# A change to a kernel

A Trainium2 kernel in Tile for eight cores. Each change is traced through the code before it is run; then its result is given, and at the end why.

## The inputs

From the reference program:

~~~python
D_MODEL = 1024
BATCH = 1
SEQ = 512
DEPTH = 2
D_MIX = D_MODEL
SSD_WIDTH = D_MIX // 2
SSD_HEADDIM = 64
SSD_HEADS = SSD_WIDTH // SSD_HEADDIM
SSD_GROUPS = 2
SSD_HEADS_PER_GROUP = SSD_HEADS // SSD_GROUPS
SSD_STATE = 128
SSD_XBC = SSD_WIDTH + 2 * SSD_GROUPS * SSD_STATE
CONV_WIDTH = 4
CHUNK = 128
ATTN_WIDTH = D_MIX - SSD_WIDTH
DIFF_HEAD_DIM = 64
DIFF_HEADS = ATTN_WIDTH // (2 * DIFF_HEAD_DIM)
DIFF_V_DIM = 2 * DIFF_HEAD_DIM
ATTN_QK = DIFF_HEADS * 2 * DIFF_HEAD_DIM
ATTN_V = DIFF_HEADS * DIFF_V_DIM
Q_BLOCK = 128
ROPE_THETA = 10000.0
D_FF = -(-(8 * D_MODEL) // (3 * 256)) * 256
IN_SPLITS = (SSD_WIDTH, SSD_XBC, SSD_HEADS, ATTN_QK, ATTN_QK, ATTN_V)
D_IN_PROJ = SSD_WIDTH + SSD_XBC + SSD_HEADS + 2 * ATTN_QK + ATTN_V
ALPHA = (2 * DEPTH) ** 0.25
BETA = (8 * DEPTH) ** -0.25
N_MOD = 6
EPS = 1e-5
kernel_name = 'hymba_ssd_diffattn_deepnorm_adaln'
_drawn_inputs = setup_float32
def setup_float32(seed: int = 0) -> dict:
    key = jax.random.key(0)
    ks = jax.random.split(key, 22)
    f32 = jnp.float32
    L = DEPTH
    def nrm(k, shape, scale):
        return jax.random.normal(k, shape, f32) * scale
    x = nrm(ks[0], (BATCH, SEQ, D_MODEL), 1.0)
    c = nrm(ks[1], (BATCH, D_MODEL), 1.0)
    w_mod = nrm(ks[2], (L, D_MODEL, N_MOD * D_MODEL), 0.01)
    b_mod = nrm(ks[3], (L, N_MOD * D_MODEL), 0.01)
    w_in = nrm(ks[4], (L, D_MODEL, D_IN_PROJ), D_MODEL ** -0.5)
    conv_w = nrm(ks[5], (L, CONV_WIDTH, SSD_XBC), CONV_WIDTH ** -0.5)
    conv_b = nrm(ks[6], (L, SSD_XBC), 0.02)
    dt0 = jnp.exp(jax.random.uniform(ks[7], (L, SSD_HEADS), f32, math.log(1e-3), math.log(1e-1)))
    dt_bias = dt0 + jnp.log(-jnp.expm1(-dt0))
    a_log = jnp.log(jax.random.uniform(ks[8], (L, SSD_HEADS), f32, 1.0, 16.0))
    d_skip = 1.0 + nrm(ks[9], (L, SSD_HEADS), 0.02)
    ssd_norm_w = 1.0 + nrm(ks[10], (L, SSD_WIDTH), 0.02)
    lam_qk = nrm(ks[11], (L, 4, DIFF_HEAD_DIM), 0.1)
    attn_norm_w = 1.0 + nrm(ks[12], (L, DIFF_V_DIM), 0.02)
    w_out = nrm(ks[13], (L, D_MIX, D_MODEL), BETA * D_MIX ** -0.5)
    ln1_g = 1.0 + nrm(ks[14], (L, D_MODEL), 0.02)
    ln1_b = nrm(ks[15], (L, D_MODEL), 0.02)
    w_gate_up = nrm(ks[16], (L, D_MODEL, 2 * D_FF), D_MODEL ** -0.5)
    w_down = nrm(ks[17], (L, D_FF, D_MODEL), BETA * D_FF ** -0.5)
    ln2_g = 1.0 + nrm(ks[18], (L, D_MODEL), 0.02)
    ln2_b = nrm(ks[19], (L, D_MODEL), 0.02)
    return {'x': x, 'c': c, 'w_mod': w_mod, 'b_mod': b_mod, 'w_in': w_in,
            'conv_w': conv_w, 'conv_b': conv_b, 'dt_bias': dt_bias, 'a_log': a_log,
            'd_skip': d_skip, 'ssd_norm_w': ssd_norm_w, 'lam_qk': lam_qk,
            'attn_norm_w': attn_norm_w, 'w_out': w_out, 'ln1_g': ln1_g, 'ln1_b': ln1_b,
            'w_gate_up': w_gate_up, 'w_down': w_down, 'ln2_g': ln2_g, 'ln2_b': ln2_b}
def setup_float32(seed=0):
    import zlib
    import numpy as np
    out = dict(_drawn_inputs(seed))
    spreads = {}
    factors = {'b_mod': 3.553, 'conv_b': 5.262, 'd_skip': 8.0, 'ssd_norm_w': 8.0, 'attn_norm_w': 8.0}
    for name, (base, spread) in spreads.items():
        noise = np.random.default_rng([zlib.crc32(name.encode()), seed]).standard_normal(out[name].shape)
        drawn = base * np.exp(spread * noise) if base else spread * noise
        out[name] = __import__('jax').numpy.asarray(drawn.astype(out[name].dtype))
    for name, factor in factors.items():
        out[name] = (out[name] * factor).astype(out[name].dtype)
    return out
def setup_inputs():
    return {k: jnp.asarray(v).astype(jnp.bfloat16) for k, v in setup_float32(0).items()}
~~~

## The kernel

This version passes the check below. Parts that the changes do not touch are left out, as marked.

~~~python
import math
import numpy as np
import ml_dtypes
from concourse import mybir
import concourse.bass as bass
BF = mybir.dt.bfloat16
F32 = mybir.dt.float32
A = mybir.AluOpType
AF = mybir.ActivationFunctionType
AX = mybir.AxisListType
CH = [0, 3, 1, 2]
CK = [0, 1, 3, 2]
# ... lines 13 to 20 left out
def _consts():
# ... lines 22 to 36 left out
    cbf = np.concatenate([nmask, rot, cos, sin, es, tri, -tri], 1).astype(ml_dtypes.bfloat16)
# ... lines 38 to 64 left out
    return (ident.astype(ml_dtypes.bfloat16), cbf, cf, chalf.astype(ml_dtypes.bfloat16), cj)
def kernel(tc, ins, outs):
# ... lines 67 to 70 left out
    cbf_d = nc.inline_tensor(cbf_np, name="cbf_d")
    cf_d = nc.inline_tensor(cf_np, name="cf_d")
    ch_d = nc.inline_tensor(ch_np, name="ch_d")
    cj_d = nc.inline_tensor(cj_np, name="cj_d")
    ps_ = nc.sync.partition_id()
# ... lines 76 to 80 left out
    with tc.sbuf_pool(name="cst", bufs=1) as cst, tc.sbuf_pool(name="wts", bufs=1) as wts, \
            tc.sbuf_pool(name="xch", bufs=1) as xch, tc.sbuf_pool(name="wk", bufs=1) as wk, \
            tc.psum_pool(name="ps", bufs=8) as psp, tc.manual_schedule(engines={mybir.EngineType.Activation, mybir.EngineType.DVE, mybir.EngineType.PE, mybir.EngineType.Pool, mybir.EngineType.SP}):
        def bank(name, dt=F32):
            return psp.tile([128, 512 if dt == F32 else 1024], dt, name=name, tag="b")
# ... lines 86 to 94 left out
        xa = cst.tile([128, 4, 1024], BF, name="xa")
# ... lines 96 to 102 left out
        def wload(o, i, depth=0):
            d = nc.sync.dma_start(out=o, in_=i)
            if gate:
                tc.add_manual_dep(d.ins, gate.pop().ins.name, SYNC, reason="gate")
            if depth and len(chain) >= depth:
                tc.add_manual_dep(d.ins, chain[-depth].ins.name, SYNC, reason="pace")
            chain.append(d)
        def load_wm(l, piece, depth=0):
            lo, n = (0, 256) if piece == 0 else (2048, 512)
            t = wts.tile([128, 8, n], BF, name=f"wm{l}{piece}", tag=f"wm{piece}")
            src = ins["w_mod"][l].rearrange("(t p) d -> p t d", p=128)[:, :, lo:lo + 8 * n][:, :, bass.ds(ps_ * n, n)]
            k = 2 if piece == 0 else 4
            for i in range(k):
                w = 8 // k
                wload(t[:, i * w:(i + 1) * w], src[:, i * w:(i + 1) * w], depth)
            wm[l, piece] = t
        load_wm(0, 0)
        for t in range(2):
            wload(xa[:, t], ins["x"][0, t * 128:(t + 1) * 128, :])
        nc.gpsimd.dma_start(out=pkA[0:64, :], in_=ins["conv_w"].rearrange("l k (r p) -> (l k r) p", p=128))
        nc.gpsimd.dma_start(out=pkA[64:80, :], in_=ins["conv_b"].rearrange("l (r p) -> (l r) p", p=128))
        nc.gpsimd.dma_start(out=pkA[80:88, :], in_=ins["ssd_norm_w"].rearrange("l (r p) -> (l r) p", p=128))
        nc.gpsimd.dma_start(out=pkA[88:90, :], in_=ins["attn_norm_w"][:, :])
        hv = cst.tile([128, 3, 2, 4], BF, name="hv")
        def load_hv(i, nm):
            nc.gpsimd.dma_start(out=hv[:, i], in_=ins[nm].rearrange("l (g e) -> g l e", g=2)[bass.ds(pg_ // 4, 1)].squeeze(0).partition_broadcast(128))
        cjf = cst.tile([128, 81], F32, name="cjf")
        load_hv(0, "dt_bias")
        nc.gpsimd.dma_start(out=cjf[:], in_=cj_d[bass.ds(pg_ % 4, 1)].squeeze(0))
        trif_ = cst.tile([128, 128], F32, name="trif")
        trif = trif_[:]
        cf = cst.tile([128, 256], F32, name="cf")
        pairm, identa = cf[:, 0:128], cf[:, 128:256]
        cbf = cst.tile([128, 1664], BF, name="cbf")
        nmask, rotm = cbf[:, 0:128], cbf[:, 128:256]
        cosT, sinT = cbf[:, 256:768], cbf[:, 768:1280]
        esum = cbf[:, 1280:1408].rearrange("p (j c) -> p j c", j=2)
        trib, ntrib = cbf[:, 1408:1536], cbf[:, 1536:1664]
        chf = cst.tile([128, 1280], BF, name="chf")
        lamt = cst.tile([128, 2, 4, 64], BF, name="lamt")
        win = {}
        def load_bc(l, ws, depth=0):
            src = ins["w_in"][l].rearrange("(t p) d -> p t d", p=128)
            for i in range(2):
                for u in range(2):
                    wload(ws[:, 4 * u:4 * u + 4, 256 + 128 * i:384 + 128 * i],
                          src[:, 4 * u:4 * u + 4, 1024 + 256 * i:1280 + 256 * i][:, :, bass.ds((ps_ // 4) * 128, 128)], depth)
        def load_win(l, depth=0):
            src = ins["w_in"][l].rearrange("(t p) d -> p t d", p=128)
            g = ps_ // 4
            h = ps_ // 2
            ws = wts.tile([128, 8, 772], BF, name=f"ws{l}", tag="ws")
            wa = wts.tile([128, 8, 384], BF, name=f"wa{l}", tag="wa")
            def part(o, i):
                for u in range(2):
# ... lines 158 to 165 stand in the diff
            if l == 0:
                load_bc(l, ws)
            if l == 0:
# ... lines 169 to 179 stand in the diff
        def load_v(l):
            full = ins["w_in"][l].rearrange("(t p) d -> p t d", p=128)
            src = full[:, :, 1544 + 1024:1544 + 1536]
            for u in range(2):
                wload(win[l][0][:, 4 * u:4 * u + 4, 512:768], full[:, 4 * u:4 * u + 4, 0:512][:, :, bass.ds((ps_ // 4) * 256, 256)])
            for u in range(2):
                wload(win[l][1][:, 4 * u:4 * u + 4, 256:384], src[:, 4 * u:4 * u + 4, bass.ds((ps_ // 2) * 128, 128)])
        wo, wgu, wdn = {}, {}, {}
        def load_wo(l):
            t = wts.tile([128, 8, 1024], BF, name=f"wo{l}", tag="wo")
            src = ins["w_out"][l].rearrange("(t p) d -> p t d", p=128)
            for i in range(8):
                wload(t[:, i], src[:, i], 3)
            wo[l] = t
        def load_ffn(l, lo=0, hi=8):
            if lo == 0:
                wgu[l] = wts.tile([128, 8, 1408], BF, name=f"wgu{l}", tag="wgu")
            t = wgu[l]
            src = ins["w_gate_up"][l].rearrange("(t p) d -> p t d", p=128)
            for s in range(lo, hi):
                k = SL[s]
                wload(t[:, k, 0:704], src[:, k, 0:2816][:, bass.ds((ps_ % 4) * 704, 704)], 4)
                wload(t[:, k, 768:1408], src[:, k, 2816:5568][:, bass.ds((ps_ % 4) * 704, 640)], 4)
            if hi == 8:
                wload(t[:, :, 704:768], src[:, :, 3456:5632][:, :, bass.ds((ps_ % 4) * 704, 64)], 4)
        def load_dn(l):
            d = wts.tile([128, 6, 1024], BF, name=f"wdn{l}", tag="wdn")
            src = ins["w_down"][l].rearrange("(s r) d -> s r d", s=4)[bass.ds(ps_ % 4, 1)].squeeze(0)
            for i in range(6):
                n = 128 if i < 5 else 64
                wload(d[0:n, i], src[i * 128:i * 128 + n], 5)
            wdn[l] = d
        lnr = {}
        rows = {}
        for nm in ["ln1_g", "ln1_b", "ln2_g", "ln2_b"]:
            rows[nm] = cst.tile([128, 2, 512], BF, name=nm)
            for l in range(2):
                lnr[nm, l] = rows[nm][:, l]
        def load_rows(names):
            for nm in names:
                for h in range(2):
                    wload(rows[nm][h * 64:(h + 1) * 64], ins[nm][:, h * 512:(h + 1) * 512].partition_broadcast(64), 6)
        moda0 = xch.tile([128, 8, 2], F32, name="moda0")
        modx = xch.tile([128, 8, 4], F32, name="modx")
        modb1 = xch.tile([128, 8, 6], F32, name="modb1")
        hrA = xch.tile([128, 8, 8, 64], BF, name="hrA")
        hrB = xch.tile([128, 8, 8, 64], BF, name="hrB")
        strc = xch.tile([128, 8, 256], BF, name="strc")
        atrc = xch.tile([128, 8, 4], F32, name="atrc")
# ... lines 229 to 233 left out
        with tc.collective(replica_groups=G8, shared_outs=shared, sems=30) as cc:
# ... lines 235 to 254 left out
            nc.vector.tensor_copy(bmo[:, :, 0:2], cC[:, :, 0:16][:, :, bass.ds(pv_ * 2, 2)])
            nc.vector.tensor_copy(bmo[:, :, 2:6], cC[:, :, 16:48][:, :, bass.ds(pv_ * 4, 4)])
# ... lines 257 to 270 left out
            def mod_add(l, piece, pm, dst):
                n, o = (2, 0) if piece == 0 else (4, 2)
                nc.vector.tensor_tensor(dst, pm[:, 0:n * MW:MW], bmo[:, l, o:o + n], A.add)
            def mod_piece(l, piece, dst):
                mod_add(l, piece, mod_mm(l, piece), dst)
            def warm(n, N=512, rhs=None):
                if n:
                    w = bank(f"warm{len(warmed)}")
                    warmed.append(w)
                    for _ in range(n):
                        nc.tensor.matmul(w[:, 0:N], lhsT=ident, rhs=(cbf[:, 0:N] if rhs is None else rhs), start=True, stop=True)
            warmed = []
            def transposes(c):
                j = CH.index(c)
                for s in range(8):
                    nc.tensor.transpose(ptxs[s][:, j * 128:(j + 1) * 128], xa[:, c, SL[s] * 128:(SL[s] + 1) * 128], ident)
# ... lines 287 to 289 left out
            gate.append(nc.vector.tensor_tensor(mm0[:], pm_[:, 0:2 * MW:MW], bmo[:, 0, 0:2], A.add))
            for t in range(2, 4):
                wload(xa[:, t], ins["x"][0, t * 128:(t + 1) * 128, :])
            colA = pack(pkA, "A")
            tok0 = bstart(moda0[:], mm0[:], "R p f -> S p R f")
            load_hv(1, "a_log")
            load_hv(2, "d_skip")
            for i, nm in enumerate(["ln1_g", "ln1_b", "ln2_g", "ln2_b"]):
                nc.gpsimd.dma_start(out=pkB[16 * i:16 * i + 16, :], in_=ins[nm].rearrange("l (r p) -> (l r) p", p=128))
            load_win(0)
            wload(cf[:], cf_d[:, 128:384])
            load_wm(0, 1, 4)
            bwait(tok0)
            anw = [cst.tile([128, 1], F32, name=f"anw{ll}") for ll in range(2)]
            der = [dict(), dict()]
            for l in range(2):
                der[l]["dg"] = cst.tile([128, 4, 5, 128], BF, name=f"dg{l}", tag="dg") if l == 0 else None
                der[l]["li"] = 0.8 - 0.6 * math.exp(-0.3 * l)
            cwo = cst.tile([128, 2, 4, 4], F32, name="cwo")
            cbo = cst.tile([128, 2, 4], F32, name="cbo")
            snw = cst.tile([128, 2, 2], F32, name="snw")
            sel = cst.tile([128, 4, 64], BF, name="sel")
            def conv_diags(l, lo=0, hi=4, eng=nc.vector):
                if l:
                    der[l]["dg"] = cst.tile([128, 4, 5, 128], BF, name="dg1", tag="dg")
                for ct in range(lo, hi):
                    for k in range(4):
                        eng.tensor_scalar(der[l]["dg"][:, ct, k], ident, cwo[:, l, k, ct:ct + 1], None, A.mult)
                    eng.tensor_scalar(der[l]["dg"][:, ct, 4], ident, cbo[:, l, ct:ct + 1], None, A.mult)
            def own_sel():
                nc.gpsimd.memset(sel[:], 0.0)
                for j in range(4):
                    nc.gpsimd.tensor_copy(sel[:, j, 16 * j:16 * j + 16], ident[:, bass.ds(pg_ * 16, 16)])
            def own_columns():
                cA = colA[:, 0:64].rearrange("p (l k r) -> p l k r", l=2, k=4)
                cB = colA[:, 64:80].rearrange("p (l r) -> p l r", l=2)
                gv = pv_ // 4
                nc.vector.tensor_scalar(cwo[:, :, :, 0:2], cA[:, :, :, 0:4][:, :, :, bass.ds(gv * 2, 2)], 0.5, None, A.mult)
                nc.vector.tensor_scalar(cwo[:, :, :, 2:3], cA[:, :, :, 4:6][:, :, :, bass.ds(gv, 1)], 0.5, None, A.mult)
                nc.vector.tensor_scalar(cwo[:, :, :, 3:4], cA[:, :, :, 6:8][:, :, :, bass.ds(gv, 1)], 0.5, None, A.mult)
                nc.vector.tensor_scalar(cbo[:, :, 0:2], cB[:, :, 0:4][:, :, bass.ds(gv * 2, 2)], 0.5, None, A.mult)
                nc.vector.tensor_scalar(cbo[:, :, 2:3], cB[:, :, 4:6][:, :, bass.ds(gv, 1)], 0.5, None, A.mult)
                nc.vector.tensor_scalar(cbo[:, :, 3:4], cB[:, :, 6:8][:, :, bass.ds(gv, 1)], 0.5, None, A.mult)
                nc.vector.tensor_copy(snw[:], colA[:, 80:88].rearrange("p (l r) -> p l r", l=2)[:, :, bass.ds(gv * 2, 2)])
                for ll in range(2):
                    nc.vector.tensor_scalar(anw[ll][:], colA[:, 88 + ll:89 + ll], 1.0 - der[ll]["li"], None, A.mult)
            own_columns()
            ah = cst.tile([128, 8], F32, name="ah")
            conv_diags(0, 0, 2)
            own_sel()
            conv_diags(0, 2, 4, nc.gpsimd)
            s1 = cst.tile([128, 8], F32, name="s1")
            m0 = moda0[:].rearrange("p r f -> p (r f)")
# ... lines 343 to 349 stand in the diff
                dst = hrA[:, s].rearrange("p r (q j) -> p j (r q)", j=4)
                src = pt[:, 0:512].rearrange("p (j n) -> p j n", j=4)
                t = SL[s]
                if s % 2 == 0:
                    nc.scalar.activation(dst, src, AF.Identity, scale=s1[:, t:t + 1], bias=m0[:, t:t + 1])
                else:
                    nc.vector.tensor_scalar(dst, src, s1[:, t:t + 1], m0[:, t:t + 1], A.mult, A.add)
            nlam, colB, xal_, tokm = [], [], [], []
            def mixer(l, hr):
                d = der[l]
                ws, wa = win[l]
                hj = hr[:].rearrange("p t r (q j) -> p t j (r q)", j=4)
                hk = hr[:].rearrange("p t r (q a b) -> p t b a (r q)", a=2, b=2)
                pkq = {}
                def kproj(lo, hi):
                    if "k" not in pkq:
                        pkq["k"] = bank(f"pk{l}")
                    for s in range(lo, hi):
                        nc.tensor.matmul(pkq["k"][:], lhsT=wa[:, SL[s], 128:256], rhs=hk[:, s], start=(s == 0), stop=(s == 7))
                def qproj(lo, hi):
                    if "q" not in pkq:
# ... lines 371 to 380 stand in the diff
                    nc.vector.tensor_copy(hs[:, uu, 3:131], hj[:, uu, bass.ds(pv_ % 4, 1)].squeeze(2))
                    after = nc.vector.tensor_scalar(hs[:, uu, 0:3], hj[:, uu, bass.ds(((pv_ % 4) * 2 + 1) % 5 % 4, 1), 125:128].squeeze(2), cjf[:, 80:81], None, A.mult)
                if l == 1:
                    wo_gain(1)
                    gate.append(after)
                    load_v(1)
                    load_wo(1)
                pdt = bank(f"pdt{l}")
                for s in range(8):
                    nc.tensor.matmul(pdt[:, 0:4], lhsT=hs[:, s, 3:131], rhs=ws[:, SL[s], 768:772], start=(s == 0), stop=(s == 7))
                dtx = wk.tile([128, 4], F32, name=f"dtx{l}", tag="dtx")
                nc.vector.tensor_tensor(dtx[:], pdt[:, 0:4], hv[:, 0, l], A.add)
                dt = wk.tile([128, 4], F32, name=f"dt{l}", tag="dt")
                nc.scalar.activation(dt[:], dtx[:], AF.Softplus)
                if l == 0:
                    nc.scalar.activation(ah[:], hv[:, 1].rearrange("p l e -> p (l e)"), AF.Exp)
# ... lines 397 to 404 stand in the diff
                    for u in range(2):
                        ct = 2 * hp + u
                        for s in range(8):
                            nc.tensor.matmul(px[:, u * 131:(u + 1) * 131], lhsT=ws[:, SL[s], ct * 128:(ct + 1) * 128], rhs=hs[:, s], start=(s == 0), stop=(s == 7))
                    nc.vector.tensor_copy(xr[:, 2 * hp:2 * hp + 2, :], px[:, 0:262].rearrange("p (u n) -> p u n", u=2))
                    if hp == 1 - l:
                        nav = wk.tile([128, 4], F32, name=f"nav{l}", tag="nav")
                        nc.vector.tensor_tensor(nav[:], dt[:], ah[:, 4 * l:4 * l + 4], A.mult)
                        av = wk.tile([128, 4], F32, name=f"av{l}", tag="av")
                        nc.vector.tensor_scalar(av[:], nav[:], -1.0, None, A.mult)
                        avb = wk.tile([128, 2, 4], BF, name=f"avb{l}", tag="avb")
                        nc.vector.tensor_copy(avb[:, 0], av[:])
# ... lines 417 to 424 stand in the diff
                    return tz, pz
                def ztanh():
                    nc.scalar.activation(tz[:], pz[:, 0:256], AF.Tanh, scale=0.5)
                def conv(hp):
                    pcv = bank(f"pcv{l}{hp}")
                    for u in range(2):
                        for k in range(4):
                            nc.tensor.matmul(pcv[:, u * 128:(u + 1) * 128], lhsT=d["dg"][:, 2 * hp + u, k], rhs=xr[:, 2 * hp + u, k:k + 128], start=(k == 0), stop=False)
                        nc.tensor.matmul(pcv[:, u * 128:(u + 1) * 128], lhsT=d["dg"][:, 2 * hp + u, 4], rhs=onesb[:], start=False, stop=True)
                    tv = wk.tile([128, 256], F32, name=f"tv{l}{hp}", tag="tv", bufs=2)
                    nc.scalar.activation(tv[:], pcv[:, 0:256], AF.Tanh)
                    nc.vector.scalar_tensor_tensor(xc[:, 2 * hp:2 * hp + 2].rearrange("p u n -> p (u n)"), tv[:], 1.0, pcv[:, 0:256], A.add, A.mult)
                pv = []
                def vproj(lo, hi):
                    if not pv:
                        pv.append(bank(f"pv{l}"))
                    for j in range(lo, hi):
                        for s in range(8):
                            nc.tensor.matmul(pv[0][:, j * 128:(j + 1) * 128], lhsT=hj[:, s, JK[j]], rhs=wa[:, SL[s], 256:384], start=(s == 0), stop=(s == 7))
                rot = {}
                def keys():
                    t1 = wk.tile([128, 512], BF, name=f"rt1{l}", tag="rt1")
                    nc.gpsimd.tensor_tensor(t1[:], kr[:], cosT, A.mult)
                    prk = bank(f"prk{l}")
                    nc.tensor.matmul(prk[:], lhsT=rotm, rhs=kr[:], start=True, stop=True)
                    rot["k"] = t1, prk
                def keys2():
                    t1, prk = rot["k"]
                    t2 = wk.tile([128, 512], BF, name=f"rt2{l}", tag="rt2")
                    nc.vector.tensor_tensor(t2[:], prk[:], sinT, A.mult)
                    return t2
                def keys3(t2):
                    kT = wk.tile([128, 512], BF, name=f"kT{l}", tag="kT")
                    nc.vector.tensor_tensor(kT[:], rot["k"][0][:], t2[:], A.add)
                    return kT
                def queries1():
                    qf = wk.tile([128, 256], BF, name=f"qr{l}", tag="qr")
                    nc.scalar.activation(qf[:], pkq["q"][:, 0:256], AF.Copy, scale=0.125)
                    q1 = wk.tile([128, 256], BF, name=f"rq1{l}", tag="rq1")
                    nc.gpsimd.tensor_tensor(q1[:], qf[:], chf[:, 768:1024], A.mult)
                    rot["q"] = q1, qf
                def queries():
                    q1, qf = rot["q"]
                    prq = bank(f"prq{l}")
                    nc.tensor.matmul(prq[:, 0:256], lhsT=rotm, rhs=qf[:], start=True, stop=True)
                    rot["q"] = q1, prq
                def queries2():
                    q1, prq = rot["q"]
                    q2 = wk.tile([128, 256], BF, name=f"rq2{l}", tag="rq2")
                    nc.vector.tensor_tensor(q2[:], prq[:, 0:256], chf[:, 1024:1280], A.mult)
                    qT = wk.tile([128, 256], BF, name=f"qT{l}", tag="qT")
                    nc.vector.tensor_tensor(qT[:], q1[:], q2[:], A.add)
# ... lines 477 to 484 left out
                    for e in range(4):
                        for i in range(2):
                            nc.tensor.matmul(rot["d"][:, e * 128:(e + 1) * 128], lhsT=avb[:, i, e:e + 1].to_broadcast([128, 128]), rhs=trib, start=False, stop=(e == 3 and i == 1))
                cse = wk.tile([128, 8], F32, name=f"cse{l}", tag="cse")
                att = wk.tile([128, 4], F32, name=f"att{l}", tag="att")
                ee = wk.tile([128, 8], F32, name=f"ee{l}", tag="ee")
                dtd = wk.tile([128, 4], F32, name=f"dtd{l}", tag="dtd")
                toks = {}
                def sums_of_steps():
                    pcs = bank(f"pcs{l}")
                    nc.tensor.matmul(pcs[:, 0:4], lhsT=trif, rhs=av[:], start=True, stop=True)
                    nc.tensor.matmul(pcs[:, 4:8], lhsT=onesf[:], rhs=av[:], start=True, stop=True)
                    nc.vector.tensor_copy(att[:], pcs[:, 4:8])
                    nc.vector.tensor_copy(cse[:, 0:4], pcs[:, 0:4])
                    toks["at"] = bstart(atrc[:], att[:], "R p f -> S p R f")
                    nc.vector.tensor_tensor(cse[:, 4:8], att[:], cse[:, 0:4], A.subtract)
                def exps_of_steps():
                    nc.scalar.activation(ee[:], cse[:], AF.Exp)
                    nc.vector.tensor_tensor(dtd[:], dt[:], ee[:, 4:8], A.mult)
                xt = wk.tile([128, 3, 128], BF, name=f"xt{l}", tag="xt")
                xs4 = xt[:, 0:2].rearrange("p i (u n) -> p (i u) n", u=2)
                def token_major():
                    ptx = bank(f"ptxs{l}", BF)
                    for i in range(3):
                        nc.tensor.transpose(ptx[:, i * 128:(i + 1) * 128], xc[:, i], ident)
                    nc.vector.tensor_copy(xt[:], ptx[:, 0:384].rearrange("p (i n) -> p i n", i=3))
                xdd = wk.tile([128, 4, 64], BF, name=f"xdd{l}", tag="xdd")
                smsg = wk.tile([128, 256], BF, name=f"smsg{l}", tag="smsg")
                xdt = wk.tile([128, 4, 64], BF, name=f"xdt{l}", tag="xdt")
                skp = wk.tile([128, 4, 64], BF, name=f"skp{l}", tag="skp")
                def state_in():
                    nc.vector.tensor_tensor(xdd[:], xs4, dtd[:].unsqueeze(2).to_broadcast([128, 4, 64]), A.mult)
                def state_out():
                    pst = bank(f"pst{l}")
                    nc.tensor.matmul(pst[:, 0:256], lhsT=xt[:, 2], rhs=xdd[:].rearrange("p e n -> p (e n)"), start=True, stop=True)
                    sm_ = nc.scalar.copy(smsg[:], pst[:, 0:256])
                    toks["st"] = bstart(strc[:], smsg[:], "R p f -> S p R f")
                    gate.append(sm_)
                    if l == 0:
                        load_wo(0)
                    load_ffn(l, 0, 7 if l == 0 else 5)
                def products():
                    nc.gpsimd.tensor_tensor(xdt[:], xs4, dt[:].unsqueeze(2).to_broadcast([128, 4, 64]), A.mult)
                    nc.gpsimd.tensor_tensor(skp[:], xs4, hv[:, 2, l].unsqueeze(2).to_broadcast([128, 4, 64]), A.mult)
                cbm = wk.tile([128, 128], BF, name=f"cbm{l}", tag="cbm")
                def inner():
                    pcb = bank(f"pcb{l}")
                    nc.tensor.matmul(pcb[:, 0:128], lhsT=xc[:, 2], rhs=xc[:, 3], start=True, stop=True)
                    nc.scalar.copy(cbm[:], pcb[:, 0:128])
                if l == 0:
# ... lines 535 to 560 stand in the diff
                    sums_of_steps()
                    t2 = keys2()
                    conv(0)
                    exps_of_steps()
                    conv(1)
                    kT = keys3(t2)
                    qproj(4, 8)
                    queries1()
                    tz, pz = zproj()
                    queries()
                    ztanh()
                    token_major()
                    inner()
                    decay1()
                    products()
                    state_in()
                    state_out()
                    decay2()
                    qT = queries2()
                pcr = rot["d"]
                bwait(toks["at"])
                nmx = wk.tile([128, 4], F32, name=f"nmx{l}", tag="nmx")
                sums = wk.tile([128, 4], F32, name=f"sums{l}", tag="sums")
                sps = []
                pr = {}
                for b in range(2):
                    banks = [bank(f"sp{l}{b * 2 + m}") for m in range(2)]
                    sps += banks
                    o = 0 if b == 0 else 256
                    for lo in range(0, o + 256, 256):
                        if lo == o:
                            for m in range(2):
                                nc.tensor.matmul(banks[m][:, o:o + 256], lhsT=ident, rhs=chf[:, 2 * o:2 * o + 256], start=True, stop=False)
# ... lines 594 to 599 stand in the diff
                def top(u):
                    nc.vector.tensor_reduce(nmx[:, u:u + 1], sps[u][:, 0:256 if u < 2 else 512], AX.X, A.max, negate=True)
                at = atrc[:].rearrange("p (g j) f -> p g j f", g=2)[:, bass.ds(pv_ // 4, 1)].squeeze(1)
                nc.vector.tensor_tensor(lt[:], cjf[:, 0:64].rearrange("p (a e b) -> p a e b", a=4, e=4),
                                        at.rearrange("p b e -> p e b").unsqueeze(1).to_broadcast([128, 4, 4, 4]), A.mult)
                nc.vector.tensor_reduce(lw[:], lt[:].rearrange("p a e b -> p (a e) b"), AX.X, A.add)
                nc.vector.tensor_tensor(lw[:], lw[:], cjf[:, 64:80], A.add)
                top(0)
                top(1)
                top(2)
                top(3)
                if l == 0:
                    lambdas()
                nc.vector.scalar_tensor_tensor(sz[:], tz[:], 1.0, pz[:, 0:256], A.add, A.mult)
                def expo(u):
                    nk = 256 if u < 2 else 512
                    pt = wk.tile([128, 512], BF, name=f"pp{l}{u}", tag=f"pp{u}")
                    nc.scalar.activation(pt[:, 0:nk], sps[u][:, 0:nk], AF.Exp, bias=nmx[:, u:u + 1], accum_out=sums[:, u:u + 1])
# ... lines 618 to 623 stand in the diff
                lm = wk.tile([128, 4, 128], BF, name=f"lm{l}", tag="lm")
                nc.scalar.activation(lm[:], pcr[:].rearrange("p (e n) -> p e n", e=4), AF.Exp)
                sze = wk.tile([128, 4, 64], F32, name=f"sze{l}", tag="sze")
                nc.gpsimd.tensor_tensor(sze[:], sz[:].rearrange("p (e n) -> p e n", e=4), ee[:, 0:4].unsqueeze(2).to_broadcast([128, 4, 64]), A.mult)
                bwait(toks["st"])
                vproj(0, 4)
                rc = wk.tile([128, 4], F32, name=f"rc{l}", tag="rc")
                dgw = wk.tile([128, 4, 128], BF, name=f"dgw{l}", tag="dgw")
                wT = wk.tile([128, 6, 128], BF, name=f"wT{l}", tag="wT")
                po = bank(f"po{l}")
                def diag(b):
                    nc.vector.reciprocal(rc[:, 2 * b:2 * b + 2], sums[:, 2 * b:2 * b + 2])
                    nc.vector.tensor_scalar(dgw[:, 2 * b], ident, rc[:, 2 * b:2 * b + 1], None, A.mult)
                    nc.vector.tensor_scalar(dgw[:, 2 * b + 1], ident, rc[:, 2 * b + 1:2 * b + 2], nlam[l][:, 0:1], A.mult, A.mult)
                def comb(b):
                    nkb = 2 if b == 0 else 4
                    o = 0 if b == 0 else 2
                    pwt = bank(f"pwt{l}{b}")
                    for i in range(nkb):
                        for m in range(2):
                            nc.tensor.matmul(pwt[:, i * 128:(i + 1) * 128], lhsT=pr[2 * b + m][:, i * 128:(i + 1) * 128], rhs=dgw[:, 2 * b + m], start=(m == 0), stop=(m == 1))
                    nc.scalar.copy(wT[:, o:o + nkb], pwt[:, 0:nkb * 128].rearrange("p (i n) -> p i n", i=nkb))
                def pov(b):
                    nkb = 2 if b == 0 else 4
                    o = 0 if b == 0 else 2
                    for i in range(nkb):
                        nc.tensor.matmul(po[:, b * 128:(b + 1) * 128], lhsT=wT[:, o + i], rhs=vs[:, i], start=(i == 0), stop=(i == nkb - 1))
                diag(0)
                comb(0)
                vs = wk.tile([128, 4, 128], BF, name=f"vs{l}", tag="vs")
                nc.scalar.copy(vs[:], pv[0][:].rearrange("p (j v) -> p j v", j=4))
                own = strc[:].rearrange("p (g j) f -> p g j f", g=2)[:, bass.ds(pv_ // 4, 1)].squeeze(1)
                owg = strc[:].rearrange("p (g j) f -> p g j f", g=2)[:, bass.ds(pg_ // 4, 1)].squeeze(1)
                wst = wk.tile([128, 3, 4, 64], BF, name=f"wst{l}", tag="wst")
                wsg = wk.tile([128, 1, 4, 64], BF, name=f"wsg{l}", tag="wsg")
                mt = wk.tile([128, 4, 128], BF, name=f"mt{l}", tag="mt")
                nc.gpsimd.tensor_tensor(wsg[:].rearrange("p j e n -> p (j e) n"), owg[:, 3:4].rearrange("p j (e n) -> p (j e) n", e=4),
                                        we[:, 12:16].unsqueeze(2).to_broadcast([128, 4, 64]), A.mult)
                nc.gpsimd.tensor_tensor(mt[:], lm[:], cbm[:].unsqueeze(1).to_broadcast([128, 4, 128]), A.mult)
                diag(1)
                nc.vector.tensor_tensor(wst[:].rearrange("p j e n -> p (j e) n"), own[:, 0:3].rearrange("p j (e n) -> p (j e) n", e=4),
                                        we[:, 0:12].unsqueeze(2).to_broadcast([128, 12, 64]), A.mult)
                comb(1)
                pov(0)
                pyo = bank(f"pyo{l}")
                for j in range(4):
                    src = wst[:, j] if j < 3 else wsg[:, 0]
                    nc.tensor.matmul(pyo[:, 0:256], lhsT=xc[:, 3], rhs=src.rearrange("p e n -> p (e n)"), start=(j == 0), stop=(j == 3))
                pov(1)
                pyd = bank(f"pyd{l}")
                for e in range(4):
                    nc.tensor.matmul(pyd[:, e * 64:(e + 1) * 64], lhsT=mt[:, e], rhs=xdt[:, e], start=True, stop=False)
# ... lines 676 to 683 left out
                nc.vector.tensor_tensor(szd[:], pyd[:, 0:256], sz[:], A.mult)
# ... lines 685 to 688 left out
                nc.vector.tensor_scalar(ss[:], ss[:], 1.0 / 128, EPS, A.mult, A.add)
                nc.vector.tensor_tensor(yg[:, 0:256], yo[:], szd[:], A.add)
                if l == 0:
                    pxl = own_tokens()
                else:
                    warm(6)
# ... lines 695 to 704 left out
                on = wk.tile([128, 2, 128], BF, name=f"on{l}", tag="on")
# ... lines 706 to 709 left out
                if l == 1:
                    warm(2)
# ... lines 712 to 719 left out
                warm(4 if l == 0 else 3)
# ... lines 721 to 765 left out
            def own_tokens():
                pxl = bank("pxl")
                for j in range(4):
                    for h2 in range(2):
                        nc.tensor.matmul(pxl[h2 * 64:(h2 + 1) * 64, :], lhsT=sel[:, j], rhs=xa[:, CH[j], h2 * 512:(h2 + 1) * 512], start=(j == 0), stop=(j == 3))
# ... lines 771 to 773 left out
            def lambda_sums():
                for ll in range(2):
                    lp = wk.tile([128, 2, 64], F32, name=f"lpr{ll}", tag="lpr", bufs=2)
                    nc.vector.tensor_tensor(lp[:], lamt[:, ll, 0:4:2], lamt[:, ll, 1:4:2], A.mult)
                    nc.vector.tensor_reduce(lsm[:, ll], lp[:], AX.X, A.add)
            def lambdas():
                for ll in range(2):
                    nl = cst.tile([128, 1], F32, name=f"nlam{ll}")
                    nc.vector.tensor_tensor(nl[:], lex[:, ll, 1:2], lex[:, ll, 0:1], A.subtract)
                    nc.vector.tensor_scalar(nl[:], nl[:], -der[ll]["li"], None, A.add)
# ... lines 784 to 804 left out
            def derive1b(l):
# ... lines 806 to 810 left out
                eng.tensor_scalar(f24(a2[:]), mvec(l, 2), 1.0, None, A.add)
                eng.tensor_tensor(ab[:, 0:8], a2[:], colB[0][:, 8 * l:8 + 8 * l], A.mult)
                eng.tensor_tensor(b2[:], colB[0][:, 16 + 8 * l:24 + 8 * l], a2[:], A.mult)
                eng.tensor_tensor(f24(ab[:, 8:16]), f24(b2[:]), mvec(l, 1), A.add)
                d["ab"] = ab
            def gain(l):
# ... lines 817 to 819 left out
                nc.vector.tensor_scalar(G[:], pg[:], 1.0, None, A.add)
# ... lines 821 to 832 left out
            def wo_gain(l):
# ... lines 834 to 839 left out
                nc.vector.tensor_scalar(GW[:], pg[:].rearrange("p (h c) -> p h c", h=2), 1.0, None, A.add)
# ... lines 841 to 845 left out
            def derive2(l):
# ... lines 847 to 850 left out
                for h in range(2):
# ... lines 852 to 854 left out
                    nc.vector.tensor_scalar(G2[:, h * 512:(h + 1) * 512], pg[:], 1.0, None, A.add)
                d["G2"] = G2
            def row_sums(name, step, mid=None):
# ... lines 858 to 872 left out
                nc.vector.tensor_tensor(sts[:, 0:1], st0[:], st1[:], A.add)
                nc.vector.tensor_scalar(sts[:, 1:2], st0[:], st1[:, 0:1], -1.0, A.add, A.mult)
                return r, sts, qs
            def gated_sum(name, pw, G, xal, mid=None, plain=False):
                t = wk.tile([128, 512], F32, name=f"nt{name}", tag="rn")
                def step(u, c, r, acc):
                    if u == 1 and plain:
                        nc.vector.scalar_tensor_tensor(r, xal[:, c], ALPHA, pw[u][:, 0:256], A.mult, A.add, accum_out=acc)
                        return
                    nc.vector.tensor_tensor(t[:, c], pw[u][:, 0:256], G[:, c], A.mult)
                    nc.vector.scalar_tensor_tensor(r, xal[:, c], ALPHA, t[:, c], A.mult, A.add, accum_out=acc)
                return row_sums(name, step, mid)
            def joined_sum(name, pr, xal):
                def step(u, c, r, acc):
                    nc.vector.scalar_tensor_tensor(r, xal[:, c], ALPHA, pr[u][:, 0:256], A.mult, A.add, accum_out=acc)
                return row_sums(name, step)
            def norm1(name, rsq, warmth=0):
                r, sts, qs = rsq
                pp = bank(f"npp{name}")
                warm(warmth)
# ... lines 893 to 895 left out
            def norm2(name, pp, warmth=0):
                warm(warmth)
                mv = wk.tile([128, 4], F32, name=f"nmv{name}", tag="nmv", bufs=2)
                nc.vector.tensor_scalar(mv[:, 1:2], pp[:, 0:1], pp[:, 1:2], pp[:, 2:3], A.mult, A.add)
# ... lines 900 to 904 left out
            def send_h(name, r, mv, rstd, av, bv, dst):
# ... lines 906 to 916 left out
                warm(8 if name == "a0" else 6)
                for x in range(2):
                    dd = hsd[:, 4 * x:4 * x + 4].rearrange("p s (q j) -> p s j q", j=4)
                    for s in range(4):
# ... lines 921 to 924 left out
                        else:
                            last[0] = nc.vector.tensor_scalar(dd[:, s], src, av[:, t:t + 1], bv[:, t:t + 1], A.mult, A.add)
# ... lines 927 to 929 left out
            def send_rows(name, r, mv, rstd, rows, dst):
# ... lines 931 to 943 left out
                warm(8 if name == "a0" else 6)
# ... lines 945 to 955 left out
            def derive3():
# ... lines 957 to 960 left out
                nc.vector.tensor_scalar(a13, ma[:, 4:8], 1.0, None, A.add)
                nc.vector.tensor_tensor(b1[:], colB[0][:, 48:56], a1[:], A.mult)
                nc.vector.tensor_tensor(b13, b13, ma[:, 0:4], A.add)
                nc.vector.tensor_tensor(a1[:], a1[:], colB[0][:, 32:40], A.mult)
                ab1[0] = (a1, b1)
            def residual(name, r, mv, rstd, g, b):
# ... lines 967 to 970 left out
                nc.gpsimd.tensor_tensor(xn[:], n[:], b, A.add)
                return xn
            def ffn(l, hr, xal):
# ... lines 974 to 977 left out
                def mm(i, lo, hi):
                    for u in range(2):
                        if (i, u) not in bk:
                            bk[i, u] = bank(f"f{l}{i}{u}")
                        for s in range(lo, hi):
                            nc.tensor.matmul(bk[i, u][:, 0:256], lhsT=wg[:, SL[s], 768 * u + i * 128:768 * u + (i + 1) * 128],
                                             rhs=hb[:, s, bass.ds(pe_ // 4, 1)].squeeze(1), start=(s == 0), stop=(s == 7))
# ... lines 985 to 999 left out
                for s in range(8):
                    nc.tensor.matmul(bt[:, 0:256], lhsT=wg[:, SL[s], 640:768],
                                         rhs=hb[:, s, bass.ds(pe_ // 4, 1)].squeeze(1), start=(s == 0), stop=(s == 7))
# ... lines 1003 to 1031 left out
                if l == 0:
# ... lines 1033 to 1037 left out
                    for j in range(2):
                        gather(j, pr, j == 1, j == 0)
                        warm(2 - 2 * j)
# ... lines 1041 to 1052 left out
                nc.vector.scalar_tensor_tensor(fo[0][:], n[0][:], sa[1][:, 0:1], lnr["ln2_b", 1], A.mult, A.add)
# ... lines 1054 to 1057 left out
                nc.vector.scalar_tensor_tensor(fo[1][:], n[1][:], sb[1][:, 0:1], lnr["ln2_b", 1], A.mult, A.add)
# ... lines 1059 to 1118 left out
~~~

## The check

Each version is built for the chip and then run in the instruction-level simulator with its race detector on. The run must end, and the outputs must be finite and agree with the reference within bounds. A version can fail by a data race, a semaphore race, a deadlock, NaN or inf, wrong values, a read of memory that it has not written, or a refusal by the build. The simulator fills memory that was never written with NaN and refuses most reads of bytes that still belong to an earlier tile. Tile gives a tile its slot at its first write; tiles of one tag take their slots in the order in which the code first writes them, while other ready work may be reordered; a deadlock over slots is found when the kernel is built.

## Change 1, to the kernel above

~~~diff
--- before.py
+++ after.py
@@ -158,8 +158,8 @@
                     wload(o[:, 4 * u:4 * u + 4], i[:, 4 * u:4 * u + 4], depth)
             def att(i):
                 part(wa[:, :, i * 128:(i + 1) * 128], src[:, :, 1544 + 512 * i:1544 + 512 * (i + 1)][:, :, bass.ds(h * 128, 128)])
+            att(1)
             if l == 1:
-                att(1)
                 att(0)
             wload(ws[:, :, 768:772], src[:, :, 1536:1544][:, :, bass.ds(g * 4, 4)], depth)
             part(ws[:, :, 0:256], src[:, :, 512:1024][:, :, bass.ds(g * 256, 256)])
@@ -169,11 +169,10 @@
                 wload(trif, cf_d[:, 0:128])
                 wload(lamt[:], ins["lam_qk"][:].partition_broadcast(128))
             if l == 0:
+                wload(cbf[:], cbf_d[:])
+                att(0)
+                wload(chf[:], ch_d[bass.ds(ps_ % 2, 1)].squeeze(0))
                 part(ws[:, :, 512:768], src[:, :, 0:512][:, :, bass.ds(g * 256, 256)])
-                att(1)
-                att(0)
-                wload(cbf[:], cbf_d[:])
-                wload(chf[:], ch_d[bass.ds(ps_ % 2, 1)].squeeze(0))
             if l == 0:
                 att(2)
             win[l] = (ws, wa)
@@ -343,7 +342,7 @@
             ptxs = [bank(f"ptx{s}", BF) for s in range(8)]
             for c in range(4):
                 transposes(c)
-            warm(8, 512, xa[:, 0, 0:512])
+            warm(5, 512, xa[:, 0, 0:512])
             nc.vector.tensor_scalar(s1[:], m0[:, 8:16], 1.0, None, A.add)
             for s in range(8):
                 pt = ptxs[s]
@@ -371,10 +370,10 @@
                         pkq["q"] = bank(f"pq{l}")
                     for s in range(lo, hi):
                         nc.tensor.matmul(pkq["q"][:, 0:256], lhsT=wa[:, SL[s], 0:128], rhs=hj[:, s, bass.ds((pe_ % 2) * 2, 2)], start=(s == 0), stop=(s == 7))
+                kproj(0, 4)
                 if l == 1:
-                    kproj(0, 4)
                     qproj(0, 4)
-                    kproj(4, 8)
+                kproj(4, 8)
                 hs = wk.tile([128, 8, 131], BF, name=f"hs{l}", tag="hs")
                 for u in range(2):
                     uu = slice(4 * u, 4 * u + 4)
@@ -397,8 +396,7 @@
                 else:
                     nc.scalar.activation(dumx[:], ones1[:], AF.Exp)
                 kr = wk.tile([128, 512], BF, name=f"kr{l}", tag="kr")
-                if l == 1:
-                    nc.vector.tensor_copy(kr[:], pkq["k"][:])
+                nc.vector.tensor_copy(kr[:], pkq["k"][:])
                 xr = wk.tile([128, 4, 131], BF, name=f"xr{l}", tag="xr")
                 for hp in range(2):
                     px = bank(f"px{l}{hp}")
@@ -417,8 +415,8 @@
                         nc.vector.tensor_tensor(avb[:, 1], av[:], avb[:, 0], A.subtract)
                 sz = wk.tile([128, 256], F32, name=f"sz{l}", tag="sz")
                 xc = wk.tile([128, 4, 128], BF, name=f"xc{l}", tag="xc")
-                def zproj():
-                    pz = bank(f"pz{l}")
+                def zproj(pz=None):
+                    pz = pz or bank(f"pz{l}")
                     for s in range(8):
                         nc.tensor.matmul(pz[:, 0:256], lhsT=hs[:, s, 3:131], rhs=ws[:, SL[s], 512:768], start=(s == 0), stop=(s == 7))
                     tz = wk.tile([128, 256], F32, name=f"tz{l}", tag="tv", bufs=2)
@@ -535,26 +533,23 @@
                     conv(0)
                     conv(1)
                     sums_of_steps()
-                    tz, pz = zproj()
-                    ztanh()
                     exps_of_steps()
+                    keys()
                     token_major()
+                    t2 = keys2()
                     products()
                     state_in()
-                    kproj(0, 8)
-                    nc.vector.tensor_copy(kr[:], pkq["k"][:])
                     lambda_sums()
+                    kT = keys3(t2)
                     state_out()
                     qproj(0, 8)
-                    keys()
                     queries1()
                     queries()
                     nc.scalar.activation(lex[:], lsm[:], AF.Exp)
+                    pz = bank(f"pz{l}")
                     inner()
-                    t2 = keys2()
                     decay1()
                     decay2()
-                    kT = keys3(t2)
                     qT = queries2()
                 else:
                     keys()
@@ -594,6 +589,8 @@
                         for m in range(2):
                             p = slice(64 * m, 64 * m + 64)
                             nc.tensor.matmul(banks[m][:, lo:lo + 256], lhsT=qT[p, b * 128:(b + 1) * 128], rhs=kT[p, lo:lo + 256], start=(lo != o), stop=True)
+                if l == 0:
+                    tz, pz = zproj(pz)
                 lt = wk.tile([128, 4, 4, 4], F32, name=f"lt{l}", tag="lt")
                 lw = wk.tile([128, 16], F32, name=f"lw{l}", tag="lw")
                 we = wk.tile([128, 16], BF, name=f"we{l}", tag="we")
@@ -618,6 +615,8 @@
                     pr[u] = pt
                 expo(0)
                 expo(1)
+                if l == 0:
+                    ztanh()
                 expo(2)
                 nc.scalar.activation(we[:], lw[:], AF.Exp)
                 expo(3)
~~~

### Trace

1. The hunks in order.
- `@@158`: `att(1)` is loaded for both layers before the `ws` parts; it writes `wa` columns 128:256.
- `@@169`: for layer 0, `cbf`, `att(0)` and `chf` are loaded before the 512:768 part of `ws`.
- `@@343`: `warm(8, ...)` becomes `warm(5, ...)` on one bank of tag "b".
- `@@371`: `kproj(0, 4)` and `kproj(4, 8)` run for both layers.
- `@@397`: the copy into `kr` runs for both layers.
- `@@417`: `zproj` takes an optional tile `pz`.
- `@@535`: the layer 0 order changes. The `zproj`/`ztanh` pair leaves, `keys`, `keys2` and `keys3` move up, and `pz = bank(...)` is made before `inner()`.
- `@@594`: for layer 0, `zproj(pz)` runs after the score matmuls.
- `@@618`: for layer 0, `ztanh()` runs after `expo(1)`.

2. Weight loads. Are all layer 0 columns still loaded exactly once? `att(1)` writes 128:256, `att(0)` writes 0:128 and `att(2)` writes 256:384 of `wa`. `ws` gets 768:772, 0:256, 256:512 through `load_bc`, and 512:768. For layer 1, `att(1)` then `att(0)` run as before, and `load_v(1)` supplies the remaining columns. Each column range has one writer. `cbf` and `chf` keep the same shapes. Tile derives a wait from each of these writes to its readers, so the changed order moves time only.

3. Warm-up. `warm(5, 512, xa[:, 0, 0:512])` issues five matmuls with `start=True, stop=True` into one bank, and nothing printed reads that bank. It closes.

4. Keys projection for layer 0. `kproj(0, 4)` runs s = 0..3 with `start=(s == 0)`, and `kproj(4, 8)` runs s = 4..7 with `stop=(s == 7)`. One group therefore spans both calls, into one bank made on the first call because `"k" not in pkq`. The rhs `hk[:, s]` comes from `hrA`, which the layer 0 loop wrote for s = 0..7 before. At s = 0 `start` clears the bits of that bank only; layer 1's `qproj(0, 4)` in between writes another bank. The copy `nc.vector.tensor_copy(kr[:], pkq["k"][:])` comes after the stop. It reads one PSUM input on the Vector engine, which is legal.

5. Moved key steps. `keys()` reads `kr` and `cosT`, both written by then, on Pool from SBUF, and `rotm` on TensorE. `keys2()` reads `rot["k"]`, set by `keys()`, and gives `t2`; `keys3(t2)` follows and sets `kT` before the score matmuls read it. `qT = queries2()` is still last, after `queries1()` and `queries()`. Each name is bound before use.

6. Bank count. Does calling `bank(f"pz{l}")` early take a slot before `inner()`? A tile takes its slot at its first write, which is in `zproj(pz)`, after the four `sp` banks are written. At that time the long-lived banks are `rot["d"]`, the four `sps` and `pz`, six of 8. The banks `pk0`, `prk0`, `pq0`, `prq0` and `pcb0` have their last reads by `kr`, `keys2`, `queries1`, `queries2` and `cbm`, all earlier in the code and none dependent on `pz`. Then `pv` makes seven; `po` is first written in `pov(0)`, after the four `expo` calls have read the `sps`. No slot cycle shows.

7. `zproj` itself. With `pz` passed in, `pz = pz or bank(...)` keeps the passed tile if its truth value is true; the printed lines do not define that truth value, and an ordinary object is true. The eight matmuls read `hs[:, s, 3:131]` and `ws[:, SL[s], 512:768]`, both still held by their last reader. `zproj` creates `tz` with tag "tv", `bufs=2`, but writes nothing into it. The only writer of `tz` is in `ztanh`: `nc.scalar.activation(tz[:], pz[:, 0:256], AF.Tanh, scale=0.5)`.

8. Who reads `tz`, and is it after the writer? The reader is printed and untouched by the diff: `nc.vector.scalar_tensor_tensor(sz[:], tz[:], 1.0, pz[:, 0:256], A.add, A.mult)`. It stands after `top(3)` and `lambdas()`, before `def expo(u)`. Trace of layer 0 in the new code:
- score matmuls;
- `tz, pz = zproj(pz)`: `pz` written, `tz` only named;
- `lt`, `lw`, `top(0)` to `top(3)`, `lambdas()`;
- the `sz` line, reading `tz` [128, 256] fp32;
- `expo(0)`, `expo(1)`;
- `ztanh()`: the first write of `tz`.
The read precedes the write in program order.

9. Could some other line write `tz` first, or could the order be mended by dependency tracking? Before the change `ztanh()` ran in the layer 0 branch, well ahead of the `sz` line; the diff removes that call. The tile is created inside this `zproj` call, so no earlier iteration wrote it. Tag "tv" has two slots, which `tv00` and `tv01` from `conv(0)` and `conv(1)` used; this third tile would reuse bytes of one of them. Dependencies follow the order of tracing, so the later activation is at best a write after a read and cannot supply the value. The `sz` operation reads a tile with no written contents: unwritten memory, or leftover bytes of a `tv` tile.

10. Layer 1. There `tz, pz = zproj()` and `ztanh()` stay in the `else` branch, before the `sz` line, so that path is sound. `pz=None` gives the fresh bank there.

11. Downstream in layer 0. `sz` feeds `sze` and `szd`, hence the gated output, so the read is live. The later `ztanh()` result has no other printed reader.

12. Weighing. The loads, the key reordering and the banks hold on the printed lines. The read of `tz` ahead of its only write is certain on every schedule, because it is fixed by code order in layer 0. The forecast is a refused read of memory that was never written or still belongs to an earlier tile. A build that stops on a tile without a slot is a less likely form of the same fault.

Verdict before the run: it reads memory that it has not written, or goes out of bounds (chance of passing: 3 in 100).

### Result

The version read memory that it had not written, or went out of bounds.

~~~text
concourse.bass_interp.WorkerFailure: Worker process crashed during simulation: 3 (exit code 1), 5 (exit code 1), 7 (exit code 1), 8 (exit code 1)
Worker 3 raised RuntimeError: Attempt to read data for sbuf tensor tz0_579 (id: 93) accessed memory that's potentially conflicting with
- tv00_442 (line 432, id: 78)
(The other workers' errors are in this exception's `raised`, and on stderr.)
~~~

## Trying a fix

Steps 8 and 9 found it: `tz0_579` (id 93) is read in `sz` before its only writer, `ztanh()`, so its bytes still belong to `tv00_442` (id 78). `sz` must follow `ztanh()`; moving `sz` keeps the deferred tanh, and its printed readers stand later.

~~~diff
--- before.py
+++ after.py
@@ -608,5 +608,4 @@
                 if l == 0:
                     lambdas()
-                nc.vector.scalar_tensor_tensor(sz[:], tz[:], 1.0, pz[:, 0:256], A.add, A.mult)
                 def expo(u):
                     nk = 256 if u < 2 else 512
@@ -618,4 +617,5 @@
                 if l == 0:
                     ztanh()
+                nc.vector.scalar_tensor_tensor(sz[:], tz[:], 1.0, pz[:, 0:256], A.add, A.mult)
                 expo(2)
                 nc.scalar.activation(we[:], lw[:], AF.Exp)
~~~

`ztanh()` now gives `tz0` its slot and values before `sz` reads them. No Vector instruction stands between the old and new places, so that engine's order is kept in both layers. The Activation work before the tanh needs nothing from `sz`, so no cycle arises. Six banks are live at `pz`, and `pz` now stays until after the tanh. A fault in left-out lines, over banks or weight slots, could still have been hidden. Chance of passing: 87 in 100.

The patched version passed the check.

The run confirms that `sz` after `ztanh()` cures the fault, with the values right; the patched version was not run on a chip. The deferred projection and tanh stay, and no printed order is added beyond what `sz` needs. By the printed lines, a place after `expo(3)` would do as well, since `sze`, the first printed reader of `sz`, stands later still.

## Why change 1 failed

The deciding rule is the check's own: most reads of bytes that still belong to an earlier tile are refused, this Vector read among them. Dependencies follow code order, so a write that stands later in the code cannot feed an earlier read. Before the change, layer 0 called `ztanh()` in its own branch, ahead of the `sz` line.

On a chip the program as written would compute `sz` without this layer's tanh, using whatever the slot held, so the gated output would be wrong there too (not run).

The trace in hindsight. The forecast was right and for the real cause; steps 8 and 9 decided it. The result settles step 9's alternative, "unwritten memory, or leftover bytes of a `tv` tile", as the second, and step 12's less likely build stop did not happen. The failing version was built and reached the simulator, and the patched version ran to its end, so step 6's forecast of no slot cycle held. Step 7's doubt about truth value stays open but does no harm: either outcome of `pz = pz or bank(...)` gives a bank, and the patched version keeps that line.

False: step 2, "`load_v(1)` supplies the remaining columns". `load_v(1)` writes only `ws` columns 512:768 and `wa` columns 256:384; layer 1's `ws` columns 256:512 are not among them, and `load_win` calls `load_bc` for layer 0 only, so their load is not on a printed line. The change does not touch that load, and the forecast did not rest on it.

To carry over. When a change moves a helper that holds a tile's only write, list every reader of that tile and check that each still comes later in the code, including readers outside the diff.
